# A change to a kernel

A Trainium2 kernel in raw Bass. Each change is traced through the code before it is run; then its result is given, and at the end why.

## The inputs

From the reference program:

~~~python
D_MODEL = 2048
BATCH = 1
SEQ = 512
DEPTH = 1
CHUNK = 64
N_PREV_CHUNKS = 8
BAND = N_PREV_CHUNKS + 1
REL_CLIP = 128
A_HEADS = 8
A_HEAD_DIM = 128
A_WIDTH = A_HEADS * A_HEAD_DIM
LRU_WIDTH = 512
LRU_BLOCKS = 8
LRU_BLOCK_DIM = LRU_WIDTH // LRU_BLOCKS
CONV_WIDTH = 4
LRU_C = 8.0
N_MEM = 256
C_HEADS = 4
C_HEAD_DIM = 128
C_WIDTH = C_HEADS * C_HEAD_DIM
MIX_WIDTH = A_WIDTH + LRU_WIDTH + C_WIDTH
IN_WIDTH = 3 * A_WIDTH + 2 * LRU_WIDTH + C_WIDTH
N_BRANCHES = 3
PEER_HEADS = 8
N_KEYS = 128
N_EXPERTS = N_KEYS * N_KEYS
PEER_QDIM = 256
PEER_HALF = PEER_QDIM // 2
PEER_TOPK = 16
TOK_BLOCK = 128
EPS = 1e-6
NEG = -1e30
kernel_name = "hybrid_chunk_attn_rglru_memxattn_peer"
~~~

The reference program's inputs, by name, type and shape:

~~~text
x: float32 [1, 512, 2048]
mem: float32 [1, 256, 2048]
norm1_g: float32 [2048]
w_in: float32 [2048, 4608]
attn_q_norm_g: float32 [128]
attn_k_norm_g: float32 [128]
rel_bias: float32 [8, 257]
conv_w: float32 [4, 512]
conv_b: float32 [512]
lru_wa: float32 [8, 64, 64]
lru_ba: float32 [512]
lru_wx: float32 [8, 64, 64]
lru_bx: float32 [512]
lru_lambda: float32 [512]
mem_norm_g: float32 [2048]
w_mem_kv: float32 [2048, 1024]
xq_norm_g: float32 [128]
xk_norm_g: float32 [128]
w_gate: float32 [2048, 6144]
b_gate: float32 [6144]
w_branch: float32 [2048, 2048]
w_o: float32 [2048, 2048]
norm2_g: float32 [2048]
w_peer_q: float32 [2048, 2048]
peer_keys: float32 [8, 2, 128, 128]
peer_u: float32 [16384, 2048]
peer_v: float32 [16384, 2048]
~~~

## The kernel

This version passes the check below. Parts that the changes do not touch are left out, as marked.

~~~python
from contextlib import ExitStack
import concourse.bass as bass
import numpy as np
from concourse import mybir
F32 = mybir.dt.float32
U32 = mybir.dt.uint32
F32R = mybir.dt.float32r
ALU = mybir.AluOpType
ACT = mybir.ActivationFunctionType
AX_X = mybir.AxisListType.X
P = 128
D = 2048
KC = D // P
S = 512
# ... lines 15 to 18 left out
HA = 8
HC = 4
DH = 128
LC = 4
# ... lines 23 to 25 left out
EXT = 3 * P
PH = 8
NKEYS = 128
# ... lines 29 to 38 stand in the diff
NEG = -1e30
LOWEST = -3.0e38
SCALE = float(DH) ** -0.5
# ... lines 42 to 54 left out
S_QC = T_QC - T_LRU
S_MIX = T_MIX - T_LRU
S_WO = T_WO - T_LRU
LAG = 4
R_U1 = 3 * PH
R_TAB = R_U1 + JG
R_V = R_TAB + 2 * JG
# ... lines 62 to 70 stand in the diff
NH = HA + HC
ORDER = (0, 2, 1, 3)
FILLS = 4 * (HC + LC)
def fills():
    before, behind, n = [[] for _ in range(NH)], [[] for _ in range(NH)], 2
# ... lines 76 to 85 left out
class Steps:
    def __init__(self, eng, sem):
        self.eng, self.sem, self.start, self.n, self.turn, self.per = eng, sem, 0, 0, None, 0
    def loop(self, turn, per, first=0):
        self.start, self.n, self.turn, self.per = self.start + self.n - first * per, 0, turn, per
    def end(self, turns):
        assert self.n == self.per, (self.n, self.per)
        self.start, self.n, self.turn = self.start + turns * self.per, 0, None
# ... lines 94 to 97 left out
    def wait(self, n=None):
        n = self.start + (self.n if n is None else n)
        self.eng.wait_ge(self.sem, n if self.turn is None else self.turn * self.per + n)
def hybrid_block(nc, x_t, mem_t, g1, g2, gmem, head_g, w_memk, w_memv, w_qk, w_lru_in, w_v, rel_rev,
                 lru_w, lru_vec, w_mix, b_gate, w_o, w_pq, keys, w_exp, u_rows, v_rows, out_t):
    ctx = ExitStack()
    with ctx:
        def sb(name, shape, dt=F32):
            return ctx.enter_context(nc.sbuf_tensor(name, shape, dt))
        def sem(name):
            return ctx.enter_context(nc.semaphore(name))
        ones = sb("ones", [P, P])
        ident = sb("ident", [P, P])
# ... lines 111 to 122 left out
        QM, KV, QC, GL, XL = 0, 4096, 12288, 14336, 16384
        MK, MV, TZ, Z = 18448, 19472, 20496, 22544
        base = -(-nc.sbuf_base // 64) * 64
        def place(name, kib, dims, dt=F32):
            return nc.alloc_sbuf_tensor_at(name, [P, *dims], dt, offset=base + int(kib * 1024))
        xT = place("xT", 0, [KC, S])
# ... lines 129 to 133 left out
        norm_hi = place("norm_hi", 0, [KC, S], F32R)
        norm_lo = place("norm_lo", 32, [KC, S], F32R)
        mix_hi = [place("mix_hi_a", 160, [12, S], F32R), place("mix_hi_b", 190.25, [4, S], F32R)]
        mix_lo = [place("mix_lo_a", 96, [HA, S], F32R), place("mix_lo_b", 152, [LC, S], F32R),
                  place("mix_lo_c", 144, [HC, S], F32R)]
        w_hi = [place(f"w_hi{i}", 80 + 16 * i, [16, P], F32R) for i in range(2)]
# ... lines 140 to 153 stand in the diff
        rst = [place(f"rst{i}", 199.5 + 0.375 * i, [3, TB]) for i in range(2)]
        g_idx = place("g_idx", 200.5, [PAIRS], U32)
        g_w = place("g_w", 201, [PAIRS])
# ... lines 157 to 162 stand in the diff
            v = arena[:, offset:offset + n]
            if len(dims) == 1:
                return v
            names = "abcd"[:len(dims)]
            return v.rearrange(f"p ({' '.join(names)}) -> p {' '.join(names)}", **dict(zip(names[1:], dims[1:])))
# ... lines 168 to 212 left out
        fv = at(MK + 704, TT, TOPK)
        ires = at(MK + 768, TT, TOPK)
        jres = at(MK + 832, TT, TOPK)
        cand = at(Z, TT, TOPK, TOPK)
        pick = at(Z + 1024, 2, TT * TOPK, TOPK)
        route = at(TZ, 3, TT, PH, TOPK)
# ... lines 219 to 225 stand in the diff
        cross_ps = [bank[0][:, 0:MEM], bank[1][:, 0:MEM], bank[2][:, 0:MEM], bank[2][:, MEM:]]
        fill_ps = [bank[3][:, :], bank[7][:, :]]
        rel_dram = nc.dram_tensor("rel_ext", [P, HA, EXT], F32)
        table_dram = nc.dram_tensor("tables", [NTB, P, NKEYS * TB], F32).ap()
        gel_dram = nc.dram_tensor("gelus", [NKEYS, P, ND], F32).ap()
# ... lines 231 to 280 left out
        g_shift, g_exp, route_ok, route_tr, route_copied = (
            sem("g_shift"), sem("g_exp"), sem("route_ok"), sem("route_tr"), sem("route_copied"))
# ... lines 283 to 288 stand in the diff
        tab_mm, tab_copied = sem("tab_mm"), sem("tab_copied")
        tab_out = [sem(f"tab_out{i}") for i in range(2)]
        gel_out = [sem(f"gel_out{i}") for i in range(2)]
        wg_in, act_raw = [sem(f"wg_in{i}") for i in range(2)], [sem(f"act_raw{i}") for i in range(2)]
        u_gelu, act_part, act_ok, y_added = sem("u_gelu"), sem("act_part"), sem("act_ok"), sem("y_added")
# ... lines 294 to 306 left out
        def _(sync):
# ... lines 308 to 312 left out
            def row(w, n):
# ... lines 314 to 317 left out
            for q in range(4):
                sync.dma_start(xT[:, 4 * q:4 * q + 4, :], x_t[:, 4 * q:4 * q + 4, :]).then_inc(x_in[q], 16)
# ... lines 320 to 343 left out
            for q in range(4):
                sync.dma_start(xT[:, 4 * q:4 * q + 4, :], x_t[:, 4 * q:4 * q + 4, :]).then_inc(x_back, 16)
# ... lines 346 to 365 left out
            def store_gelu(e, b):
                sync.wait_ge(u_gelu, e + 1)
                sync.dma_start(gel_dram[bass.ds(e, 1)].rearrange("a p n -> p (a n)"), gel[b][:, :]).then_inc(gel_out[b], 16)
# ... lines 369 to 395 left out
            def store_table(block, b):
                sync.wait_ge(tab_copied, 8 * block + 8)
# ... lines 398 to 405 left out
            for block in range(NTB):
                table_block(block // 2, block % 2, block == 0)
            def load_weights(g, a):
                sync.dma_start(wg[a], table_dram[:, :, bass.ds(JG * TB * g, JG * TB)].rearrange("t p n -> p t n")
                               ).then_inc(wg_in[a], 16)
# ... lines 411 to 417 stand in the diff
            load_expert(n + 3, 1)
            for b in range(2):
                sync.wait_ge(tab_out[b], 16 * (NTB // 2))
            load_weights(0, 0)
            load_gelus(0, 0)
            for n in range(R_TAB + NTB + 1, R_V):
                store_gelu(n - E_R - 1, (n + 1) % 2)
                load_expert(n + 3, (n + 1) % 2)
            with sync.Fori(0, NG - LAG) as g:
                for q in range(2 * JG):
# ... lines 428 to 432 left out
                    if q == 2:
                        sync.wait_ge(act_ok, JG * g + JG)
# ... lines 435 to 441 left out
            for k in range(LAG):
                for q in range(JG):
# ... lines 444 to 449 left out
                    if k < LAG - 1 and q == 0:
                        sync.wait_ge(act_ok, JG * (NG - LAG + k + 1))
                        sync.wait_ge(tile_done, T_PQ + n)
                        load_weights(NG - LAG + k + 1, (k + 1) % 2)
                    if k < LAG - 1 and q == 1:
                        load_gelus(NG - LAG + k + 1, (k + 1) % 2)
            for b in range(4):
# ... lines 457 to 463 stand in the diff
        def _(pool):
            nc.gpsimd.memset(ident[:, :], 0.0).then_inc(pool_step, 1)
# ... lines 466 to 468 left out
            pool.affine_select(out=ident[:, :], in_=ident[:, :], compare_op=ALU.not_equal, fill=1.0, base=0,
# ... lines 470 to 472 left out
            def low_part(slot, number):
                for q in range(4):
                    part = slice(4 * q, 4 * q + 4)
                    pool.wait_ge(quarter_hi, 4 * number + q + 1)
                    nc.gpsimd.tensor_tensor(p_lo[:, part, :], ring[slot][:, part, :], p_hi[:, part, :].bitcast(F32),
                                            ALU.subtract).then_inc(quarter_lo, 1)
# ... lines 479 to 494 left out
            def fill_low(i):
                number, q = S_QC + 1 + i // 4, i % 4
                part = slice(4 * q, 4 * q + 4)
                pool.wait_ge(quarter_hi, 4 * number + q + 1)
                nc.gpsimd.tensor_tensor(p_lo[:, part, :], ring[number % 2][:, part, :], p_hi[:, part, :].bitcast(F32),
                                        ALU.subtract).then_inc(quarter_lo, 1)
# ... lines 501 to 537 left out
            def add_square(c):
# ... lines 539 to 541 left out
                nc.gpsimd.tensor_tensor(sqx, xk, xk, ALU.mult).then_inc(x2_sq, 1)
                pool.wait_ge(x2_sq, c + 1)
                nc.gpsimd.tensor_tensor(sumsq, sumsq, sqx, ALU.add).then_inc(x2_sum, 1)
# ... lines 545 to 550 left out
            def low(n, b):
                pool.wait_ge(split_hi, n + 1)
                nc.gpsimd.tensor_tensor(w_lo[b][:, :, :], ring[b][:, :, :], w_hi[b][:, :, :].bitcast(F32),
                                        ALU.subtract).then_inc(split_lo, 1)
            pool.wait_ge(split_lo, 3)
            low(3, 1)
            with pool.Fori(2, R_DVE // 2) as t:
# ... lines 558 to 583 stand in the diff
                return nc.scalar.activation(out, in_, func, **kw)
            for dst, src in ((vecs[:, 0:KC], g1), (vecs[:, KC:2 * KC], g2), (vecs[:, 2 * KC:], gmem),
                             (hgain[:, :], head_g), (bgate[:, :], b_gate), (lvec[:, :, :], lru_vec)):
                act_e.dma_start(dst, src).then_inc(vec_in, 16)
# ... lines 588 to 599 left out
            for q in range(4):
                act_e.wait_ge(x_in[q], 16)
                f(xsq[:, 4 * q:4 * q + 4, :], xT[:, 4 * q:4 * q + 4, :], ACT.Square).then_inc(x_sq, 1)
            def head_root(n, width, number):
                act_e.wait_ge(head_ss, number)
# ... lines 605 to 626 left out
            def high_part(slot, number, tiles, used, quarters=range(4)):
                act_e.wait_ge(pair_in[slot], 16 * tiles)
                for q in quarters:
                    if q < 3:
                        act_e.wait_ge(part_used, 3 * number + q - 2)
                    else:
                        act_e.wait_ge(tile_done, used)
                    part = slice(4 * q, 4 * q + 4)
                    f(p_hi[:, part, :], ring[slot][:, part, :]).then_inc(quarter_hi, 1)
# ... lines 636 to 694 left out
            def exps(h):
                e = h % 2
                for i in range(TT):
                    if h < HA:
                        q = ORDER[i]
                        act_e.wait_ge(at_a.shifted, TT * h + i + 1)
                        f(band_s(e, q), band_s(e, q), ACT.Exp, bias=nmax[:, e, q:q + 1],
                          accum_out=ssum[:, e, q:q + 1]).then_inc(at_a.exped, 1)
                    else:
                        act_e.wait_ge(at_c.shifted, TT * (h - HA) + (i + 1 if i < 2 else TT))
                        f(cross_s(e, i), cross_ps[i], ACT.Exp, bias=nmax[:, e, i:i + 1], scale=SCALE,
                          accum_out=ssum[:, e, i:i + 1]).then_inc(at_c.exped, 1)
# ... lines 707 to 719 left out
            def fill_high(i):
                number, k = S_QC + 1 + i // 4, i // 4
# ... lines 722 to 783 left out
            for c in range(KC):
                act_e.wait_ge(h2_made, c + 1)
                f(h_hi[:, c, :], h2[c % 2]).then_inc(h2_hi, 1)
# ... lines 787 to 790 left out
            def gelu(e, n, b, first=False):
# ... lines 792 to 794 left out
                f(gel[b][:, :], bank[BANK_U[b]][:, 0:ND], ACT.Gelu_apprx_tanh).then_inc(u_gelu, 1)
# ... lines 796 to 804 left out
            def third_high(q):
                part = slice(4 * q, 4 * q + 4)
                f(w_hi[0][:, part, :], ring[0][:, part, :]).then_inc(third_hi if q < 3 else split_hi, 1)
# ... lines 808 to 833 left out
            for j in range(JG):
# ... lines 835 to 837 left out
                if j == TOK_AFTER:
                    act_e.wait_ge(tok_mm, 1)
                    for b in range(4):
                        f(h_tok[:, 4 * b:4 * b + 4, :], bank[4 + b][:, :].rearrange("p (a n) -> p a n", a=4)).then_inc(tok_copied, 1)
                if j == EXP_AFTER:
                    act_e.wait_ge(g_shift, 1)
                    gv = route[:, 2, :, :, :].rearrange("p m h k -> p (m h k)")
                    f(gv, gv, ACT.Exp).then_inc(g_exp, 1)
# ... lines 846 to 852 stand in the diff
                    gelu(n - E_R - 1, n - 1, (b + 1) % 2)
                    high_ahead(n - 1, (b + 1) % 2)
                    act_e.wait_ge(tab_out[b], 16 * t)
                elif b:
                    gelu(n - E_R - 1, n - 1, 0)
                    high_ahead(n - 1, 0)
                for q in range(8):
                    act_e.wait_ge(tab_mm, 16 * t + 8 * b + q + 1)
                    f(wt[b][:, :, 4 * q:4 * q + 4].rearrange("p j t -> p t j"),
                      bank[4 + q % 4][:, :].rearrange("p (t j) -> p t j", t=4)).then_inc(tab_copied, 1)
            for b in range(2):
                table_block(0, b, True)
            with act_e.Fori(1, NTB // 2) as t:
                for b in range(2):
                    table_block(t, b, False)
# ... lines 868 to 873 stand in the diff
                    if q < JG:
                        act_e.wait_ge(tile_done, n + T_PQ + 1)
                    else:
                        e = JG * g + JG * LAG + q - JG
                        act_e.wait_ge(tile_done, n + T_PQ + 1)
# ... lines 879 to 887 stand in the diff
            with act_e.Fori(G_TURN + 1, NG - LAG) as g:
                expert_pair(g)
# ... lines 890 to 893 left out
        def _(dve):
# ... lines 895 to 901 left out
            for q in range(1, 4):
# ... lines 903 to 905 left out
                v.tensor_tensor(msq[:, 0:4, :], msq[:, 0:4, :], msq[:, 4 * q:4 * q + 4, :], ALU.add).then_inc(mem_acc, 1)
# ... lines 907 to 910 left out
            for c in range(KC):
                v.scalar_tensor_tensor(out=memT[:, c, :], in0=memT[:, c, :], scalar=vecs[:, 2 * KC + c:2 * KC + c + 1],
                                       in1=rt[0][:, 0:MEM], op0=ALU.mult, op1=ALU.mult).then_inc(mem_h, 1)
# ... lines 914 to 916 left out
            v.scalar_tensor_tensor(out=sp[:, 0, :], in0=lam, scalar=-1.0, in1=lam, op0=ALU.mult, op1=ALU.max).then_inc(lam_abs, 1)
            def head_norm(n, dst, width, gain, number):
                dve.wait_ge(head_rt, number)
# ... lines 920 to 924 left out
            for q in range(1, 4):
# ... lines 926 to 928 left out
                v.tensor_tensor(xsq[:, 0:4, :], xsq[:, 0:4, :], xsq[:, 4 * q:4 * q + 4, :], ALU.add).then_inc(x_acc, 1)
# ... lines 930 to 934 left out
            for c in range(KC + 1):
                if c < KC:
                    v.scalar_tensor_tensor(out=hT[:, c, :], in0=xT[:, c, :], scalar=vecs[:, c:c + 1],
                                           in1=rtx, op0=ALU.mult, op1=ALU.mult).then_inc(h_made, 1)
                if c:
                    dve.wait_ge(h_high, c)
                    v.tensor_tensor(norm_lo[:, c - 1, :], hT[:, c - 1, :], norm_hi[:, c - 1, :].bitcast(F32),
                                    ALU.subtract).then_inc(h_ready, 1)
# ... lines 943 to 955 left out
            v.tensor_tensor(sp[:, 5, :], s4, z, ALU.add).then_inc(sp_ok, 1)
# ... lines 957 to 999 left out
            def take(h):
# ... lines 1001 to 1008 left out
                for i, q in enumerate(ORDER):
# ... lines 1010 to 1012 left out
                    row = band_s(e, q)
# ... lines 1014 to 1108 left out
            for c in range(KC + 1):
                if c < KC:
                    if c >= 2:
                        dve.wait_ge(h2_ready, c - 1)
                    v.scalar_tensor_tensor(out=h2[c % 2], in0=xT[:, c, :], scalar=vecs[:, KC + c:KC + c + 1],
                                           in1=rt2, op0=ALU.mult, op1=ALU.mult).then_inc(h2_made, 1)
# ... lines 1115 to 1119 left out
            for q in range(4):
                part = slice(4 * q, 4 * q + 4)
# ... lines 1122 to 1127 left out
            v.tensor_copy(ident_r[:, :], ident[:, :]).then_inc(ident_ok, 1)
# ... lines 1129 to 1145 left out
            with dve.Fori(0, PH // 2) as t:
                st.loop(t, 2 * (15 * TT + 10))
                for e in range(2):
# ... lines 1149 to 1169 left out
                    for side in range(2):
                        dst = route[:, side, :, bass.ds(2 * t + e, 1), :].rearrange("p m a k -> p m (a k)")
# ... lines 1172 to 1175 left out
            step(v.reduce_max(gmx, gv, AX_X))
            v.tensor_tensor(gv, gv, gmx.unsqueeze(2).to_broadcast([P, TT * PH, TOPK]), ALU.subtract).then_inc(g_shift, 1)
            dve.wait_ge(g_exp, 1)
            step(v.reduce_sum(gsum, gv, AX_X))
            step(v.reciprocal(grec, gsum))
            v.tensor_tensor(gv, gv, grec.unsqueeze(2).to_broadcast([P, TT * PH, TOPK]), ALU.mult).then_inc(route_ok, 1)
# ... lines 1182 to 1187 stand in the diff
                dve.wait_ge(split_hi, number)
                v.tensor_tensor(w_lo[b][:, :, :], ring[b][:, :, :], w_hi[b][:, :, :].bitcast(F32), ALU.subtract
                                ).then_inc(split_lo, 1)
            dve.wait_ge(split_lo, R_DVE)
            def one_hots(t, b, first):
                v.tensor_copy(rst[b][:, :, :], routeT[:, :, bass.ds(2 * TB * t + TB * b, TB)]).then_inc(oh_i, 1)
                for q in range(4):
# ... lines 1195 to 1202 left out
                    for i in range(HT):
                        c = HT * q + i
                        v.tensor_scalar(ohB[q][:, i, :], iota[:, :], rst[b][:, 1, c:c + 1], rst[b][:, 2, c:c + 1],
                                        ALU.is_equal, ALU.mult).then_inc(oh_b, 1)
                    if q == 1:
                        low((b + 1) % 2, 2 * t + b + R_TAB + 2)
            for b in range(2):
                one_hots(0, b, True)
            with dve.Fori(1, NTB // 2) as t:
# ... lines 1212 to 1229 stand in the diff
            for j in range(JG):
                weigh(0, 0, j)
# ... lines 1232 to 1248 stand in the diff
                    v.tensor_tensor(xT[:, c, 0:ND], xT[:, c, 0:ND], bank[4 + c % 4][:, 0:ND], ALU.add).then_inc(y_added, 1)
            def experts(g, gathered):
                for q in range(2 * JG):
                    n = 2 * JG * g + q + R_V
                    if q < JG:
                        add_outputs(n, q)
                    low(q % 2, n + 3)
                    if q == 11:
                        dve.wait_ge(wg_in[0], 16 * g + 32)
                        dve.wait_ge(act_raw[0], 16 * g + 32)
                    if 11 <= q < 15:
                        weigh(g + 1, 0, 2 * (q - 11))
                        weigh(g + 1, 0, 2 * (q - 11) + 1)
                    gathered(g, q)
            def dots(g, q):
# ... lines 1264 to 1287 stand in the diff
            for k in range(LAG):
                a = (k + 1) % 2
                for q in range(JG):
# ... lines 1291 to 1294 left out
                    if k < LAG - 1 and q == 3:
                        dve.wait_ge(wg_in[a], 16 * (NG - LAG + 1 + (k + 1) // 2) if a == 0 else 16 * (k // 2 + 1))
                        dve.wait_ge(act_raw[a], 16 * (NG - LAG + 1 + (k + 1) // 2) if a == 0 else 16 * (k // 2 + 1))
# ... lines 1298 to 1309 stand in the diff
            def mm(out, lhsT, rhs, start=True, stop=True):
                return nc.tensor.matmul(out, lhsT, rhs, start=start, stop=stop)
            def project(n, out, rhs):
                landed(pe, n)
                for k in range(KC):
                    ins = mm(out, ring[n % SLOTS][:, k, :], rhs(k), start=(k == 0), stop=(k == KC - 1))
                ins.then_inc(tile_done, 1)
            def head_sum(n, width, number):
                pe.wait_ge(head_sq, number)
                mm(bank[4 + n % 2][:, 0:width], ones[:, :], sq[n % 2][:, 0:width]).then_inc(head_ss, 1)
# ... lines 1320 to 1358 left out
            def project_split(number, out, r_hi, r_lo, between=None):
                for q in range(4):
                    pe.wait_ge(quarter_lo, 4 * number + q + 1)
# ... lines 1362 to 1368 left out
            def lru_gates(p):
                side = p // 2
                pe.wait_ge(lw_in, 64)
                for k in (2 * (p % 2), 2 * (p % 2) + 1):
# ... lines 1373 to 1375 left out
                    mm(bank[6 + k % 2][:, :], lw[:, side, k, :], xc[:, k, :]).then_inc(lru_mm, 1)
# ... lines 1377 to 1428 left out
            def turn(h):
# ... lines 1430 to 1497 left out
            with pe.Fori(0, KC) as c:
# ... lines 1499 to 1503 left out
                first = (0, HA, HA + LC, KC)
# ... lines 1505 to 1551 left out
            def u_tile(e, n, b, out, first=False, between=None):
                pe.wait_ge(split_lo, n + 1)
                if not first:
                    pe.wait_ge(u_gelu, e - 1)
                for part in range(4):
                    ins = u_quarter(b, out, part)
                    if part == 1 and between is not None:
                        between()
                ins.then_inc(tile_done, 1)
# ... lines 1561 to 1578 left out
            for part in range(4):
                if part < 3:
                    pe.wait_ge(third_lo, part + 1)
# ... lines 1582 to 1592 left out
            for j in range(JG):
                n = R_U1 + j
                u_tile(n - E_R, n, n % 2, bank[BANK_U[n % 2]][:, 0:ND])
                if j == TOK_AFTER:
                    pe.wait_ge(ident_ok, 1)
# ... lines 1598 to 1605 stand in the diff
                    pe.wait_ge(tok_copied, 4)
                    for w in range(3):
                        for m in range(TG):
                            ins = nc.tensor.transpose(bank[4 + w][:, m * P:(m + 1) * P],
                                                      route[:, w, m, :, :].rearrange("p h k -> p (h k)"), ident[:, :])
                        ins.then_inc(route_tr, 1)
            pe.wait_ge(route_copied, 3)
            def tables(t, b, first):
                n = 2 * t + b + R_TAB
                for q in range(4):
                    k = 8 * t + 4 * b + q
                    pe.wait_ge(oh_a, k + 1)
                    pe.wait_ge(oh_b, HT * k + HT)
                    for half in range(2):
                        if not (first and b == 0 and q < 2):
                            pe.wait_ge(tab_copied, 2 * k + half - 3)
# ... lines 1622 to 1626 left out
                    if q == 0:
                        pe.wait_ge(split_lo, n + 1)
                        pe.wait_ge(u_gelu, n - E_R - 1)
                    ins = u_quarter(b, bank[BANK_U[b]][:, 0:ND], q)
                ins.then_inc(tile_done, 1)
            for b in range(2):
                tables(0, b, True)
# ... lines 1634 to 1642 stand in the diff
                    if c % 2 == 0:
                        pe.wait_ge(split_lo, n0 + c // 2 + 1)
                    pe.wait_ge(y_added, KC * g + c + KC - 3)
                    for j in range(JG):
                        if c == 0:
# ... lines 1648 to 1654 stand in the diff
                v_products(g, 0, 2 * JG * g + R_V)
                for j in range(JG):
                    pe.wait_ge(split_lo, 2 * JG * g + R_V + JG + j + 1)
                    pe.wait_ge(u_gelu, JG * g + JG * LAG + j - 3)
                    for part in range(4):
                        ins = u_quarter(j % 2, bank[j % 4][:, 0:ND], part)
# ... lines 1661 to 1667 stand in the diff
                    ins.then_inc(tail_tr, 1)
def stationary(w):
    k, n = w.shape
# ... lines 1671 to 1714 left out
~~~

## The check

Each version is built for the chip and then run in the instruction-level simulator with its race detector on. The run must end, and the outputs must be finite and agree with the reference within bounds. A version can fail by a data race, a semaphore race, a deadlock, NaN or inf, wrong values, a read of memory that it has not written, or a refusal by the build. The simulator fills memory that was never written with NaN and refuses most reads of bytes that still belong to an earlier tile. The race detector takes semaphore waits and drains, with what follows from them, as order. Queue order serves between TensorE's matmuls and transposes, except in the row-tile case below; on another engine it does not order a compute instruction's write after an earlier compute instruction's read, whatever the distance. It also counts as data races, when nothing orders them, two engines on one PSUM bank and 32-partition quadrant, reads included; two matmuls from different row tiles of one tiling mode into one bank and quadrant; and two Pool instructions in which different Q7 cores both read or both write the same 16 partitions, the cores being counted from each operand's start partition. A wait on an engine's compute instruction covers its earlier compute instructions. Most reads of SBUF or PSUM bytes last written under another tensor's name are refused, padding included.

## Change 1, to the kernel above

~~~diff
--- before.py
+++ after.py
@@ -29,10 +29,13 @@
 TOPK = 16
 JG = 8
 NG = NKEYS // JG
-ND = S - P
+NX = 16
+NS = P // NX
+TM = S - P
+ND = TM - NX
 TG = TT - 1
 TB = 32
-NTB = ND // TB
+NTB = TM // TB
 HT = TB // 4
 PAIRS = PH * TOPK
 EPS = 1e-6
@@ -62,9 +65,12 @@
 R_DVE = R_TAB + 1
 TOK_AFTER, EXP_AFTER, ROUTE_AFTER = 4, 5, 6
 BANK_U = (2, 3)
-G_TURN = 6
-N_DOT = (PAIRS - JG) // G_TURN
-N_ADD = 2 * JG + 2
+ROWS_U = PAIRS + TOPK
+N_FIRST = 4
+N_DOT = 2 * JG + 4
+G_TURN = (ROWS_U - N_FIRST) // N_DOT
+N_TURN = 2 * JG + 2
+N_ADD = 2 * JG + 6
 R_TAIL = R_V + 2 * JG * (NG - LAG)
 R_END = R_TAIL + JG * LAG
 E_R = 2 * PH
@@ -140,14 +146,16 @@
         w_lo = [place(f"w_lo{i}", 88 + 16 * i, [16, P], F32R) for i in range(2)]
         h_hi = place("h_hi", 32, [KC, S], F32R)
         h_lo = place("h_lo", 112, [KC, S], F32R)
-        h_tok = place("h_tok", 32, [KC, S])[:, :, ND:]
-        g_acc = place("g_acc", 112, [KC, S])[:, :, ND:]
-        ohA = [place("ohA", 112, [KC, S])[:, HT * i:HT * i + HT, ND:] for i in range(2)]
+        h_tok = place("h_tok", 32, [KC, S])[:, :, TM:]
+        x_tok = place("x_tok", 112, [KC, S])[:, :, TM:]
+        g_acc = place("g_acc", 32, [KC, S])[:, :, TM:]
+        x_acc2 = place("x_acc2", 112, [KC, S])[:, :, TM:]
+        ohA = [place("ohA", 112, [KC, S])[:, HT * i:HT * i + HT, TM:] for i in range(2)]
         ohB = [place(f"ohB{i}", 180.5 + 4 * i, [HT, P]) for i in range(4)]
         wt = [place(f"wt{i}", (144, 164.5)[i], [NKEYS, TB]) for i in range(2)]
-        act_hi = [place("act_hi", 144, [JG, ND], F32R)[:, :, :], place("act_hi2", 32, [KC, S], F32R)[:, 0:JG, 0:ND]]
-        act_lo = [place("act_lo", 156, [JG, ND], F32R)[:, :, :], place("act_lo2", 32, [KC, S], F32R)[:, JG:, 0:ND]]
-        act_in = [place("act_in", 156, [JG, ND])[:, :, :], place("act_in2", 32, [KC, S])[:, JG:, 0:ND]]
+        act_hi = [place("act_hi", 144, [JG, TM], F32R)[:, :, :], place("act_hi2", 32, [KC, S], F32R)[:, 0:JG, 0:TM]]
+        act_lo = [place("act_lo", 156, [JG, TM], F32R)[:, :, :], place("act_lo2", 32, [KC, S], F32R)[:, JG:, 0:TM]]
+        act_in = [place("act_in", 156, [JG, TM])[:, :, :], place("act_in2", 32, [KC, S])[:, JG:, 0:TM]]
         wg = [place("wg", 168, [NTB, JG * TB])[:, :, :], place("wg2", 112, [KC, S])[:, 0:NTB, 0:JG * TB]]
         grow = [place(f"grow{i}", 180 + 8 * i, [D]) for i in range(2)]
         gel = [place(f"gel{i}", 196.5 + 1.5 * i, [ND]) for i in range(2)]
@@ -157,6 +165,13 @@
         g_dot = place("g_dot", 201.5, [PAIRS])
         g_act = place("g_act", 202, [PAIRS])
         g_col = [place(f"g_col{i}", 202.5 + i / 16, [1], U32) for i in range(4)]
+        x_of = place("x_of", 201.5, [PAIRS], U32)
+        x_wof = place("x_wof", 202, [PAIRS])
+        x_idx = place("x_idx", 200.25, [TOPK], U32)
+        x_w = place("x_w", 200.3125, [TOPK])
+        x_dot = place("x_dot", 200.375, [TOPK])
+        x_act = place("x_act", 200.4375, [TOPK])
+        x_sel = place("x_sel", 202.75, [NX])
         ident_r = place("ident_r", 203, [P], F32R)
         def at(offset, *dims):
             n = int(np.prod(dims))
@@ -219,7 +234,7 @@
         gmx = at(MV, TT * PH)
         gsum = at(MV + 32, TT * PH)
         grec = at(MV + 64, TT * PH)
-        routeT = at(XL, 3, ND)
+        routeT = at(XL, 3, TM)
         bank = [ctx.enter_context(nc.psum_tensor(f"bank{i}", [P, S], F32)) for i in range(8)]
         t_ps = [bank[4][:, :], bank[5][:, 0:3 * P], bank[6][:, 0:2 * P], bank[5][:, 3 * P:]]
         band_ps = [bank[0][:, 3 * P:], bank[2][:, 0:2 * P], bank[0][:, 0:3 * P], bank[1][:, :]]
@@ -283,6 +298,8 @@
         ident_ok, tok_mm, tok_copied = sem("ident_ok"), sem("tok_mm"), sem("tok_copied")
         acc_zero, gath_col, gath_free, gath_gelu, gath_act = (
             sem("acc_zero"), sem("gath_col"), sem("gath_free"), sem("gath_gelu"), sem("gath_act"))
+        x_ready, x_put, x_made, x_mm, x_copied, x_spread = (
+            sem("x_ready"), sem("x_put"), sem("x_made"), sem("x_mm"), sem("x_copied"), sem("x_spread"))
         gath_in = [sem(f"gath_in{i}") for i in range(2)]
         tail_tr, tail_added = sem("tail_tr"), sem("tail_added")
         oh_i, oh_a, oh_b = sem("oh_i"), sem("oh_a"), sem("oh_b")
@@ -411,7 +428,8 @@
             def load_gelus(g, a):
                 for b in range(2):
                     sync.wait_ge(gel_out[b], 64 * g + 64)
-                sync.dma_start(act_in[a], gel_dram[bass.ds(JG * g, JG)].rearrange("j p n -> p j n")).then_inc(act_raw[a], 16)
+                sync.dma_start(act_in[a][:, :, 0:ND], gel_dram[bass.ds(JG * g, JG)].rearrange("j p n -> p j n")
+                               ).then_inc(act_raw[a], 16)
             n = R_TAB + NTB
             store_gelu(n - E_R - 1, 1)
             store_table(NTB - 1, 1)
@@ -457,7 +475,7 @@
                 sync.wait_ge(y_added, KC * NG + 4 * b + 4)
                 sync.dma_start(out_t[:, 4 * b:4 * b + 4, 0:ND], xT[:, 4 * b:4 * b + 4, 0:ND]).then_inc(out_done, 16)
             for b in range(4):
-                sync.wait_ge(tail_added, b + 1)
+                sync.wait_ge(tail_added, b + 2)
                 sync.dma_start(out_t[:, 4 * b:4 * b + 4, ND:], xT[:, 4 * b:4 * b + 4, ND:]).then_inc(out_done, 16)
             sync.wait_ge(out_done, 16 * 8)
         @block.gpsimd
@@ -558,26 +576,41 @@
                 for b in range(2):
                     low(2 * t + b, b)
             low(R_DVE - 1, (R_DVE - 1) % 2)
-            def column(number, i, b):
-                nc.gpsimd.tensor_copy(g_col[b][:, :], g_idx[:, bass.ds(i, 1)]).then_inc(gath_col, 1)
-            def gather(number, rows, t, last):
+            pool.wait_ge(x_ready, 2)
+            for k in range(NS):
+                part, of = slice(NX * k, NX * k + NX), slice(TOPK * k, TOPK * k + TOPK)
+                pool.dma_start(x_idx[part, :], x_of[P - NX:, of]).then_inc(x_put, 16)
+                pool.dma_start(x_w[part, :], x_wof[P - NX:, of]).then_inc(x_put, 16)
+            def column(index, i, b):
+                nc.gpsimd.tensor_copy(g_col[b][:, :], index[:, bass.ds(i, 1)]).then_inc(gath_col, 1)
+            def gather(first, rows, index, t, following=None):
                 for b in range(4):
-                    pool.wait_ge(gath_free, 4 * t + b + 1 + number * PAIRS)
-                    pool.wait_ge(gath_col, 4 * t + b + 1 + number * PAIRS)
+                    pool.wait_ge(gath_free, 4 * t + b + 1 + first)
+                    pool.wait_ge(gath_col, 4 * t + b + 1 + first)
                     pool.sem_inc(pool_held, 1)
                     pool.indirect_dma_start(grow[b % 2][:, :], None, rows, bass.IndirectOffsetOnAxis(g_col[b][:, :], 0)
                                             ).then_inc(gath_in[b % 2], 16)
-                    if not last or b < 2:
-                        column(number, 4 * t + b + 2, (b + 2) % 4)
-                    elif number == 0:
-                        column(1, b - 2, b - 2)
+                    if following is None or b < 2:
+                        column(index, 4 * t + b + 2, (b + 2) % 4)
+                    else:
+                        column(following, b - 2, b - 2)
+            def gather_all(first, rows, index, count, following):
+                with pool.Fori(0, count // 4 - 1) as t:
+                    gather(first, rows, index, t)
+                gather(first, rows, index, count // 4 - 1, following)
+            pool.wait_ge(x_copied, 4)
+            for k in range(NS):
+                pool.dma_start(x_tok[NX * k:NX * k + NX, :, :], grow[1][0:NX, :].rearrange("p (a n) -> p a n", a=KC)
+                               ).then_inc(x_spread, 16)
+            pool.wait_ge(x_put, 32 * NS)
+            pool.wait_ge(x_spread, 16 * NS)
             pool.wait_ge(gath_free, 1)
             for b in range(2):
-                column(0, b, b)
-            for number, rows in enumerate((u_rows, v_rows)):
-                with pool.Fori(0, PAIRS // 4 - 1) as t:
-                    gather(number, rows, t, False)
-                gather(number, rows, PAIRS // 4 - 1, True)
+                column(g_idx, b, b)
+            gather_all(0, u_rows, g_idx, PAIRS, x_idx)
+            gather_all(PAIRS, u_rows, x_idx, TOPK, g_idx)
+            gather_all(ROWS_U, v_rows, g_idx, PAIRS, x_idx)
+            gather_all(ROWS_U + PAIRS, v_rows, x_idx, TOPK, x_idx)
         @block.scalar
         def _(act_e):
             def f(out, in_, func=ACT.Copy, **kw):
@@ -846,7 +879,7 @@
                 if j == ROUTE_AFTER:
                     for k in range(3):
                         act_e.wait_ge(route_tr, k + 1)
-                        f(routeT[:, k, :], bank[4 + k][:, 0:ND]).then_inc(route_copied, 1)
+                        f(routeT[:, k, :], bank[4 + k][:, 0:TM]).then_inc(route_copied, 1)
             def table_block(t, b, first):
                 n = 2 * t + b + R_TAB
                 if not first:
@@ -868,6 +901,10 @@
             for n in range(R_TAB + NTB - 1, R_V):
                 gelu(n - E_R, n, n % 2)
                 high_ahead(n, n % 2)
+                if n == R_TAB + NTB:
+                    act_e.wait_ge(x_mm, 1)
+                    for b in range(4):
+                        f(grow[1][0:NX, S * b:S * b + S], bank[4 + b][0:NX, :]).then_inc(x_copied, 1)
             def expert_pair(g, turn=False):
                 for q in range(2 * JG):
                     n = 2 * JG * g + q + R_V
@@ -879,9 +916,10 @@
                         act_e.wait_ge(gel_out[q % 2], 8 * e - 8 * (q % 2))
                         f(gel[q % 2][:, :], bank[q % 4][:, 0:ND], ACT.Gelu_apprx_tanh).then_inc(u_gelu, 1)
                     high_ahead(n, q % 2)
-                    if turn and q == JG:
-                        act_e.wait_ge(gath_free, 2 + PAIRS)
+                    if turn and q == 0:
+                        act_e.wait_ge(gath_free, 2 + ROWS_U)
                         f(g_act[:, :], g_dot[:, :], ACT.Gelu_apprx_tanh).then_inc(gath_gelu, 1)
+                        f(x_act[:, :], x_dot[:, :], ACT.Gelu_apprx_tanh).then_inc(gath_gelu, 1)
             with act_e.Fori(0, G_TURN) as g:
                 expert_pair(g)
             expert_pair(G_TURN, True)
@@ -1182,6 +1220,11 @@
             gi, gj, gw = (route[:, w, TG, :, :].rearrange("p h k -> p (h k)") for w in range(3))
             step(v.scalar_tensor_tensor(out=g_idx[:, :], in0=gi, scalar=float(NKEYS), in1=gj, op0=ALU.mult, op1=ALU.add))
             step(v.tensor_copy(g_w[:, :], gw))
+            xi, xj, xw = (route[:, w, TG - 1, :, :].rearrange("p h k -> p (h k)") for w in range(3))
+            v.scalar_tensor_tensor(out=x_of[:, :], in0=xi, scalar=float(NKEYS), in1=xj, op0=ALU.mult, op1=ALU.add
+                                   ).then_inc(x_ready, 1)
+            v.tensor_copy(x_wof[:, :], xw).then_inc(x_ready, 1)
+            v.reduce_sum(x_sel[:, :], ident[:, :].rearrange("p (s t) -> p t s", s=NS), AX_X).then_inc(x_made, 1)
             dve.wait_ge(tok_mm, 1)
             dve.wait_ge(route_copied, 3)
             def low(b, number):
@@ -1212,18 +1255,19 @@
                 for b in range(2):
                     one_hots(t, b, False)
             dve.wait_ge(tab_mm, 8 * NTB)
-            v.memset(g_acc, 0.0).then_inc(acc_zero, 1)
             dve.sem_inc(y_added, KC)
             for n in range(R_TAB + NTB + 1, R_V):
                 low(n % 2, n + 1)
             def weigh(g, a, j):
-                raw = act_in[a][:, j, :]
-                v.tensor_tensor(raw.rearrange("p (a b) -> p a b", a=NTB), raw.rearrange("p (a b) -> p a b", a=NTB),
-                                wg[a][:, :, TB * j:TB * j + TB], ALU.mult).then_inc(act_part, 1)
-                dve.wait_ge(act_part, 2 * JG * g + 2 * j + 1)
-                v.tensor_copy(act_hi[a][:, j, :], raw).then_inc(act_part, 1)
-                dve.wait_ge(act_part, 2 * JG * g + 2 * j + 2)
-                v.tensor_tensor(act_lo[a][:, j, :], raw, act_hi[a][:, j, :].bitcast(F32), ALU.subtract).then_inc(act_ok, 1)
+                raw, full = act_in[a][:, j, 0:ND], NTB - 1
+                whole = raw[:, 0:full * TB].rearrange("p (a b) -> p a b", a=full)
+                v.tensor_tensor(whole, whole, wg[a][:, 0:full, TB * j:TB * j + TB], ALU.mult).then_inc(act_part, 1)
+                rest = raw[:, full * TB:]
+                v.tensor_tensor(rest, rest, wg[a][:, full, TB * j:TB * j + TB - NX], ALU.mult).then_inc(act_part, 1)
+                dve.wait_ge(act_part, 3 * JG * g + 3 * j + 2)
+                v.tensor_copy(act_hi[a][:, j, 0:ND], raw).then_inc(act_part, 1)
+                dve.wait_ge(act_part, 3 * JG * g + 3 * j + 3)
+                v.tensor_tensor(act_lo[a][:, j, 0:ND], raw, act_hi[a][:, j, 0:ND].bitcast(F32), ALU.subtract).then_inc(act_ok, 1)
             dve.wait_ge(wg_in[0], 16)
             dve.wait_ge(act_raw[0], 16)
             dve.sem_inc(gath_free, 2)
@@ -1232,17 +1276,31 @@
                 if j % 4 == 3:
                     low(j // 4, R_V + j // 4 + 1)
             dve.wait_ge(tok_copied, 4)
+            dve.wait_ge(x_put, 32 * NS)
+            def a_row(n, b):
+                dve.wait_ge(gath_in[b], 8 * n + 16 - 8 * b)
+                return grow[b][:, :].rearrange("p (a n) -> p a n", a=KC)
             def dot(i, b):
-                dve.wait_ge(gath_in[b], 8 * i + 16 - 8 * b)
-                row = grow[b][:, :].rearrange("p (a n) -> p a n", a=KC)
+                row = a_row(i, b)
                 v.scalar_tensor_tensor(out=row, in0=row, scalar=1.0, in1=h_tok, op0=ALU.mult, op1=ALU.mult,
                                        accum_out=g_dot[:, bass.ds(i, 1)]).then_inc(gath_free, 1)
+            def x_row_dot(i, b):
+                row = a_row(i + PAIRS, b)
+                v.scalar_tensor_tensor(out=row, in0=row, scalar=1.0, in1=x_tok, op0=ALU.mult, op1=ALU.mult,
+                                       accum_out=x_dot[:, i:i + 1]).then_inc(gath_free, 1)
             def gather_add(i, b):
-                dve.wait_ge(gath_in[b], 8 * i + (16 - 8 * b) + 8 * PAIRS)
-                dve.wait_ge(gath_free, i + PAIRS + 2)
-                row = grow[b][:, :].rearrange("p (a n) -> p a n", a=KC)
+                row = a_row(i + ROWS_U, b)
+                dve.wait_ge(gath_free, i + ROWS_U + 2)
                 v.scalar_tensor_tensor(out=g_acc, in0=row, scalar=g_act[:, bass.ds(i, 1)], in1=g_acc,
                                        op0=ALU.mult, op1=ALU.add).then_inc(gath_free, 1)
+            def x_row_add(i, b):
+                row = a_row(i + ROWS_U + PAIRS, b)
+                dve.wait_ge(gath_free, i + ROWS_U + PAIRS + 2)
+                v.scalar_tensor_tensor(out=x_acc2, in0=row, scalar=x_act[:, i:i + 1], in1=x_acc2,
+                                       op0=ALU.mult, op1=ALU.add).then_inc(gath_free, 1)
+            for i in range(N_FIRST):
+                dot(i, i % 2)
+            dve.wait_ge(x_spread, 16 * NS)
             def add_outputs(n, q):
                 dve.wait_ge(tile_done, n + T_PQ + 1)
                 for c in (2 * q, 2 * q + 1):
@@ -1264,24 +1322,40 @@
                 extra = (0, 3, 6, 9)
                 i = q + sum(x < q for x in extra)
                 for more in range(1 + (q in extra)):
-                    dot(N_DOT * g + i + more, (i + more) % 2)
+                    dot(N_DOT * g + N_FIRST + i + more, (i + more) % 2)
+            def last_dots(g, q):
+                extra = (0, 3, 6, 9)
+                i = N_DOT * g + N_FIRST + q + sum(x < q for x in extra)
+                for k in range(i, i + 1 + (q in extra)):
+                    if k < PAIRS:
+                        dot(k, k % 2)
+                    else:
+                        x_row_dot(k - PAIRS, k % 2)
+                    if k == PAIRS - 1:
+                        dve.wait_ge(gath_free, 2 + PAIRS)
+                        v.memset(g_acc, 0.0).then_inc(acc_zero, 1)
             def turn(g, q):
-                if q < JG:
-                    dot(N_DOT * G_TURN + q, q % 2)
-                if q == JG:
-                    dve.wait_ge(gath_gelu, 1)
+                if q == 0:
+                    dve.wait_ge(gath_gelu, 2)
                     v.tensor_tensor(g_act[:, :], g_act[:, :], g_w[:, :], ALU.mult).then_inc(gath_act, 1)
-                    dve.wait_ge(gath_act, 1)
-                    dve.wait_ge(acc_zero, 1)
-                if q >= JG:
-                    gather_add(q - JG, q % 2)
+                    v.tensor_tensor(x_act[:, :], x_act[:, :], x_w[:, :], ALU.mult).then_inc(gath_act, 1)
+                    dve.wait_ge(gath_free, 2 + ROWS_U)
+                    v.memset(x_acc2, 0.0).then_inc(acc_zero, 1)
+                    dve.wait_ge(gath_act, 2)
+                    dve.wait_ge(acc_zero, 2)
+                    return
+                extra = (3, 8, 13)
+                i = q - 1 + sum(x < q for x in extra)
+                for k in range(i, i + 1 + (q in extra)):
+                    gather_add(k, k % 2)
             def added(g, q):
-                extra = (2, 6)
+                extra = (0, 2, 5, 8, 11, 14)
                 i = q + sum(x < q for x in extra)
                 for more in range(1 + (q in extra)):
-                    gather_add(N_ADD * (g - G_TURN - 1) + JG + i + more, (i + more) % 2)
-            with dve.Fori(0, G_TURN) as g:
+                    gather_add(N_ADD * (g - G_TURN - 1) + N_TURN + i + more, (i + more) % 2)
+            with dve.Fori(0, G_TURN - 1) as g:
                 experts(g, dots)
+            experts(G_TURN - 1, last_dots)
             experts(G_TURN, turn)
             with dve.Fori(G_TURN + 1, NG - LAG) as g:
                 experts(g, added)
@@ -1298,12 +1372,19 @@
                     if k < LAG - 1 and 3 <= q < 7:
                         weigh(NG - LAG + k + 1, a, 2 * (q - 3))
                         weigh(NG - LAG + k + 1, a, 2 * (q - 3) + 1)
-                    i = JG + N_ADD * (NG - LAG - G_TURN - 1) + JG * k + q
-                    if i < PAIRS:
-                        gather_add(i, i % 2)
+                    extra = (2, 5) if k < LAG - 1 else (3,)
+                    i = N_TURN + N_ADD * (NG - LAG - G_TURN - 1) + (JG + 2) * k + q + sum(x < q for x in extra)
+                    for m in range(i, i + 1 + (q in extra)):
+                        if m < PAIRS:
+                            gather_add(m, m % 2)
+                        elif m < ROWS_U:
+                            x_row_add(m - PAIRS, m % 2)
+            dve.wait_ge(tail_tr, 1)
+            v.tensor_tensor(xT[:, :, ND:TM], xT[:, :, ND:TM], bank[4][:, 0:KC * NX].rearrange("p (a n) -> p a n", a=KC),
+                            ALU.add).then_inc(tail_added, 1)
             for b in range(4):
-                dve.wait_ge(tail_tr, b + 1)
-                v.tensor_tensor(xT[:, 4 * b:4 * b + 4, ND:], xT[:, 4 * b:4 * b + 4, ND:],
+                dve.wait_ge(tail_tr, b + 2)
+                v.tensor_tensor(xT[:, 4 * b:4 * b + 4, TM:], xT[:, 4 * b:4 * b + 4, TM:],
                                 bank[b][:, :].rearrange("p (a n) -> p a n", a=4), ALU.add).then_inc(tail_added, 1)
         @block.tensor
         def _(pe):
@@ -1598,8 +1679,8 @@
                     pe.wait_ge(sc_copied, 2 * PH)
                     for c in range(KC):
                         dst = bank[4 + c // 4][:, (c % 4) * P:(c % 4 + 1) * P]
-                        mm(dst, h_hi[:, c, ND:], ident_r[:, :], start=True, stop=False)
-                        ins = mm(dst, h_lo[:, c, ND:], ident_r[:, :], start=False, stop=True)
+                        mm(dst, h_hi[:, c, TM:], ident_r[:, :], start=True, stop=False)
+                        ins = mm(dst, h_lo[:, c, TM:], ident_r[:, :], start=False, stop=True)
                     ins.then_inc(tok_mm, 1)
                 if j == ROUTE_AFTER:
                     pe.wait_ge(route_ok, 1)
@@ -1634,9 +1715,16 @@
             with pe.Fori(1, NTB // 2) as t:
                 for b in range(2):
                     tables(t, b, False)
+            def x_tokens():
+                pe.wait_ge(tab_copied, 8 * NTB)
+                for c in range(KC):
+                    dst = bank[4 + c // 4][0:NX, (c % 4) * P:(c % 4 + 1) * P]
+                    mm(dst, h_hi[:, c, ND:TM], ident_r[:, :], start=True, stop=False)
+                    ins = mm(dst, h_lo[:, c, ND:TM], ident_r[:, :], start=False, stop=True)
+                ins.then_inc(x_mm, 1)
             for n in range(R_TAB + NTB, R_V):
-                u_tile(n - E_R, n, n % 2, bank[BANK_U[n % 2]][:, 0:ND])
-            pe.wait_ge(tab_copied, 8 * NTB)
+                u_tile(n - E_R, n, n % 2, bank[BANK_U[n % 2]][:, 0:ND], False, x_tokens if n == R_TAB + NTB else None)
+            pe.wait_ge(x_copied, 4)
             def v_products(g, a, n0):
                 for c in range(KC):
                     b = (c // 2) % 2
@@ -1648,7 +1736,7 @@
                             pe.wait_ge(act_ok, JG * g + j + 1)
                         part = JG * (c % 2) + j
                         ins = split_mm(bank[4 + c % 4][:, 0:ND], w_hi[b][:, part, :], w_lo[b][:, part, :],
-                                       act_hi[a][:, j, :], act_lo[a][:, j, :], j == 0, j == JG - 1)
+                                       act_hi[a][:, j, 0:ND], act_lo[a][:, j, 0:ND], j == 0, j == JG - 1)
                     if c % 2:
                         ins.then_inc(tile_done, 1)
             with nc.Fori(0, NG - LAG, engines=[pe.engine], head_slot={pe.engine: 0}) as g:
@@ -1661,7 +1749,12 @@
                     ins.then_inc(tile_done, 1)
             for k in range(LAG):
                 v_products(NG - LAG + k, k % 2, R_TAIL + JG * k)
-            pe.wait_ge(gath_free, 2 + 2 * PAIRS)
+            pe.wait_ge(gath_free, 2 + 2 * ROWS_U)
+            pe.wait_ge(x_made, 1)
+            pe.wait_ge(y_added, KC * NG + 13)
+            for c in range(KC):
+                ins = mm(bank[4][:, NX * c:NX * c + NX], x_acc2[:, c, :], x_sel[:, :])
+            ins.then_inc(tail_tr, 1)
             for c in range(KC):
                 ins = nc.tensor.transpose(bank[c // 4][:, (c % 4) * P:(c % 4 + 1) * P], g_acc[:, c, :], ident[:, :])
                 if c % 4 == 3:
~~~

### Trace

1. Hunks in order.
- Constants: TM=384, ND=368, NX=16, NS=8, NTB=384/32=12; ROWS_U=144, N_FIRST=4, N_DOT=20, G_TURN=7, N_TURN=18, N_ADD=22.
- Places: `h_tok`/`g_acc` at 32 KiB cols 384:, `x_tok`/`x_acc2`/`ohA` at 112 cols 384:, act buffers keep row width TM; new `x_of`, `x_wof`, `x_idx`, `x_w`, `x_dot`, `x_act`, `x_sel`; `routeT` is TM wide.
- Six semaphores.
- Sync: gelu load into 0:ND; `tail_added` wait b+2.
- Pool: 16 index/weight DMAs, 8 row-spread DMAs, four gather runs.
- ACT: `routeT` copy, copies into `grow[1]`, a second gelu at q==0.
- DVE: index/weight/selector build, `weigh` split, new dots and adds, tail.
- PE: `x_tokens`, `x_copied` wait, tail matmuls in bank 4.

2. Bytes of the new places. `rst` ends at 199.5+0.75=200.25. `x_idx`, `x_w`, `x_dot`, `x_act` are 64 B each: 200.25, .3125, .375, .4375, ending at 200.5 where `g_idx` begins. `x_of` equals `g_dot` (201.5–202) and `x_wof` equals `g_act` (202–202.5). `g_col[3]` ends near 202.691; `x_sel` is 202.75–202.8125; `ident_r` starts at 203. `gel` shrinks. Among these small places only the two pairs are shared. Earlier users of these bytes lie in lines left out.

3. Does `g_dot` overwrite `x_of` while the DMAs read it? Sixteen DMAs of 16 give `x_put`=256, and DVE has `dve.wait_ge(x_put, 32 * NS)`=256 before the first dot. ACT writes `g_act` only after `gath_free` ≥ 146, later in DVE's chain. Closed. The DMAs themselves wait `x_ready` 2. Each fills 16 partitions, k=0..7 covering all 128, so `x_idx` and `x_w` are fully written.

4. Route reads. `step(...)` on `g_idx` and `g_w` precedes `x_of`, and a wait on a later DVE instruction covers the gate multiply. `x_wof` reads `route` plane 2. Can `ohB[0]` on the same engine overwrite it? If the arena starts at 96 KiB (as `mix_lo_c` at 144 matching QC suggests), plane 2 tile 2 is about 181.06–181.56, inside `ohB[0]` (180.5–184.5). Queue order does not cover that write after the read. The `ohB` operation takes `rst` as pointer scalars written by the copy that increments `oh_i`; a DVE wait on `oh_i` is needed there and would cover `x_wof`. Its line falls in the omitted 1195–1202, so nothing printed shows a failure. `wt[1]` is written by ACT after `tab_mm`, which follows `oh_b`, later on DVE.

5. `x_sel`: `ident` viewed p t s and summed over s gives 1 where p%16==t. [128,16,8] into [128,16], fp32, legal. PE waits `x_made` 1. Closed.

6. `x_tokens` runs at n=R_TAB+12 between parts of a U tile; that tile's accumulation is in bank 2 or 3. It waits `tab_copied` 96, so banks 4–7 are no longer read by ACT. Could this deadlock? ACT makes all 96 copies before its gelu for this tile. Each output [16,128] opens and closes its group before the next in the bank. h columns 368:384 are untouched: `wg2` uses columns 0:256 and `act_hi2` comes only in the tail. ACT then reads partitions 0:16 after `x_mm`, and PE's `x_copied` 4 precedes the V products in banks 4–7.

7. `grow[1]` (188–196) overlies `ohB`. The table matmuls precede `x_mm` on PE, so the ACT write is ordered. Pool spreads it after `x_copied` 4 into `x_tok`, over `ohA` bytes; their PE readers precede `x_mm` too. The first gather follows `x_spread` 128, so it cannot overwrite a live source. The Trainium skill's DMA page warns that two DMAs sharing one semaphore make an intermediate count meaningless; both new waits take the full total. Closed.

8. Gather counts. Row n waits `gath_free` n+1 with the initial 2, hence row n-2 consumed. Column n+2 is made after gather n; 128 and 16 are multiples of 4, so `g_col` slots continue. `following` supplies columns 0 and 1 of the next run. The last run makes two spare columns; row n-2's gather has completed by then, so they overwrite no live index. `a_row`: n=0 gives 16, n=1 gives 16, n=271 gives 8·271+8=2176=16·136. Correct.

9. Dot schedule: 4 first, then 16+4=20 a group. Groups 0–5 reach row 123. `last_dots(6)` runs 124–143; after 127 it waits `gath_free` 130 and zeroes `g_acc` over `h_tok`. Rows 128–143 use `x_tok` and fill all 16 columns of `x_dot`. Final count 146.

10. Turn. ACT in group 7 waits 146 at q==0, after `high_ahead`; DVE at q==0 does `add_outputs`, `low`, then waits `gath_gelu` 2. Row 143 finished in group 6, so no cycle appears. `x_acc2` is zeroed after 146, once `x_tok` reads are over; `gath_act` 2 and `acc_zero` 2 follow. q=1→0, q=3→2,3, q=15→17: 18 rows.

11. Adds: groups 8–11 take 22 each, 18..105. Tail k=0..2 takes 10 each, 106..135; k=3 takes 136..144 and m=144 is skipped by `m < ROWS_U`. All 144 are covered once. Does a new accumulate read an unfinished sum? `gather_add` waits i+146 and `x_row_add` waits i+274, each the exact count after the previous row. Final `gath_free` is 2+288=290, as PE waits.

12. `weigh`: 11·32=352 columns plus 16 gives 368; `wg[a][:, 11, ...]` takes the first 16 of 32. Three `act_part` per tile: waits 3(8g+j)+2 and +3 match order (0,0): 2, 3; (0,7): 23, 24; (15,7): 383, 384. Loads and PE reads stop at 0:ND, so columns 368:384 of the act tiles are never read.

13. Routing tables still cover 384 tokens: three transposes fill bank columns 0:384 and `routeT` copies 0:TM, 12 blocks of 32. `u_quarter`'s right operand is left out; the printed outputs are 0:ND wide.

14. Tail. `y_added` starts at 16; c=12 of group 15 brings it to 16+240+13=269, equal to `KC * NG + 13`, so DVE's last read of bank 4 is done. out = `x_acc2[:,c,:]`.T @ `x_sel`: [128,16] fp32, sums the eight partitions of each token, 256 columns inside the bank. Transposes use banks 0–3. `tail_tr` runs 1..5 and `tail_added` 1..5; sync's b+2 covers both the extra columns and quarter b. `out_done` 128 still holds.

15. Values. Partition 16k+t takes pairs 16k..16k+15 of token 368+t, as `x_of[112+t]`; `x_tok` holds that token in layout c·128+n, matching the gathered rows. Weights use the same permutation. Consistent.

16. Weighing: the riskiest access is the reuse of `grow[1]` and `x_tok`, closed by `pool.wait_ge(x_spread, 16 * NS)` and `x_copied`. What remains is unseen: the `oh_i` wait, the right operand of `u_quarter` and earlier users of the new places. No printed line fails, so a pass is the forecast.

Verdict before the run: it passes the check (chance of passing: 84 in 100).

### Result

The version passed the check. It also gave the right result on a Trainium2 chip.

## Why change 1 passed

A near version read memory that it had not written, or went out of bounds:

~~~text
RuntimeError: Attempt to read data for sbuf tensor act_in_87 (id: 58) accessed memory that's potentially conflicting with
  - wt0_81 (line 133, 
~~~

From that version to this one:

~~~diff
--- before.py
+++ after.py
@@ -1260,11 +1260,13 @@
                 low(n % 2, n + 1)
             def weigh(g, a, j):
-                raw = act_in[a][:, j, :]
-                v.tensor_tensor(raw.rearrange("p (a b) -> p a b", a=NTB), raw.rearrange("p (a b) -> p a b", a=NTB),
-                                wg[a][:, :, TB * j:TB * j + TB], ALU.mult).then_inc(act_part, 1)
-                dve.wait_ge(act_part, 2 * JG * g + 2 * j + 1)
-                v.tensor_copy(act_hi[a][:, j, :], raw).then_inc(act_part, 1)
-                dve.wait_ge(act_part, 2 * JG * g + 2 * j + 2)
-                v.tensor_tensor(act_lo[a][:, j, :], raw, act_hi[a][:, j, :].bitcast(F32), ALU.subtract).then_inc(act_ok, 1)
+                raw, full = act_in[a][:, j, 0:ND], NTB - 1
+                whole = raw[:, 0:full * TB].rearrange("p (a b) -> p a b", a=full)
+                v.tensor_tensor(whole, whole, wg[a][:, 0:full, TB * j:TB * j + TB], ALU.mult).then_inc(act_part, 1)
+                rest = raw[:, full * TB:]
+                v.tensor_tensor(rest, rest, wg[a][:, full, TB * j:TB * j + TB - NX], ALU.mult).then_inc(act_part, 1)
+                dve.wait_ge(act_part, 3 * JG * g + 3 * j + 2)
+                v.tensor_copy(act_hi[a][:, j, 0:ND], raw).then_inc(act_part, 1)
+                dve.wait_ge(act_part, 3 * JG * g + 3 * j + 3)
+                v.tensor_tensor(act_lo[a][:, j, 0:ND], raw, act_hi[a][:, j, 0:ND].bitcast(F32), ALU.subtract).then_inc(act_ok, 1)
             dve.wait_ge(wg_in[0], 16)
             dve.wait_ge(act_raw[0], 16)
~~~

The easiest place to break is the narrowing of the gelu load. `load_gelus` now writes `act_in[a][:, :, 0:ND]`, with ND = 368, while `act_in[0]` keeps rows of TM = 384. Columns 368 to 383 of each row are therefore never loaded under the name `act_in`.

`wt0` lies at 144 KiB and holds 128 × 32 × 4 = 16,384 bytes, so it ends at 160 KiB. `act_in` starts at 156 KiB with 1,536-byte rows. The unloaded 64 bytes of rows 0 and 1, at offsets 1,472 and 3,008, fall inside `wt0`. The message names `act_in_87` and `wt0_81`. The near version's `raw = act_in[a][:, j, :]` read the whole row and met those bytes, likely at `weigh(0, 0, 0)`.

The rule comes from the check: most reads of SBUF or PSUM bytes last written under another tensor's name are refused.

The line that prevents it is `raw, full = act_in[a][:, j, 0:ND], NTB - 1`. The product is split as 11 × 32 + 16 = 368 columns, and the copy and subtraction use the same width. The second product adds an increment, so the waits become `3 * JG * g + 3 * j + 2` and `+ 3`: 2 and 3 for the first tile, 383 and 384 for the last.

The trace in hindsight. The forecast was right. Step 12 decided it: 352 + 16 = 368 columns, and the `act_part` waits recount correctly. Its closing reason names only loads and PE reads; it leaves out the DVE copy and subtraction, also cut to 0:ND, and `wt0`, whose bytes the near version read. Step 16 ranked `grow[1]` and `x_tok` as riskiest, which the near run's message does not name.



Step 4 rested on a guessed arena start and on an `oh_i` wait in left-out lines. Step 2 left open earlier users of the new places, and step 13 the operand of `u_quarter`. The pass shows that the check found no fault in them; it does not print those lines.

To carry over. When a change narrows the load of a placed buffer but keeps its row width, check that every later read, whole-row elementwise instructions included, stops at the loaded columns, and recount the semaphore waits where a split adds an increment.
